# A change to a kernel

A Trainium2 kernel in raw Bass. Each change is traced through the code before it is run; then its result is given, and at the end why.

## The inputs

From the reference program:

~~~python
D_MODEL = 1024
BATCH = 1
SEQ = 1024
DEPTH = 1
DEC_BATCH = 8
DEC_SEQ = 8
PAST_LEN = 2048
PAGE_SIZE = 128
HEAD_DIM = 64
N_HEADS_ATTN = 8
N_KV_HEADS = 2
HEADS_PER_KV = N_HEADS_ATTN // N_KV_HEADS
D_ATTN = N_HEADS_ATTN * HEAD_DIM
D_KV = N_KV_HEADS * HEAD_DIM
N_BRANCH = 3
N_HEADS_RWKV = 8
D_RWKV = N_HEADS_RWKV * HEAD_DIM
D_MIX = D_ATTN + D_RWKV
ROT_DIM = HEAD_DIM // 4
ROPE_THETA = 500000.0
BLOCK_CMP = 32
STRIDE_CMP = 16
BLOCK_SLC = 64
N_SELECT = 16
N_LOCAL = 2
WINDOW = 512
QBLOCK = 128
RANK_W = 32
RANK_A = 32
RANK_G = 64
D_FF = 4 * D_MODEL
SHIFT_COLS = 3 * D_RWKV + RANK_W + RANK_A + RANK_G
IN_COLS = D_ATTN + 6 * D_KV + N_BRANCH * N_HEADS_ATTN + SHIFT_COLS
NORM_EPS = 1e-6
GN_EPS = 64e-5
NEG = -1e30
FORCED_SCORE = 1e9
kernel_name = 'nsa_rwkv7_hybrid_decode_step'
~~~

The reference program's inputs, by name, type and shape:

~~~text
x_prompt: float32 [1, 1024, 1024]
x_sample: float32 [8, 8, 1024]
cache_cmp_kv: float32 [1, 160, 128, 2, 2, 64]
cache_slc_kv: float32 [1, 160, 128, 2, 2, 64]
cache_win_kv: float32 [1, 8, 512, 2, 2, 64]
state_wkv: float32 [1, 8, 8, 64, 64]
state_shift: float32 [1, 8, 1664]
page_table: int32 [8, 16]
norm1_g: float32 [1, 1024]
w_in: float32 [1, 1024, 2968]
q_norm_g: float32 [1, 64]
k_norm_g: float32 [1, 3, 64]
gate_b: float32 [1, 24]
cmp_pe: float32 [1, 2, 32, 64]
cmp_w: float32 [1, 2, 32, 64, 64]
shift_mu: float32 [1, 1664]
w0: float32 [1, 512]
w2: float32 [1, 32, 512]
a0: float32 [1, 512]
a2: float32 [1, 32, 512]
vres0: float32 [0, 512]
vres2: float32 [0, 32, 512]
g2: float32 [1, 64, 512]
k_k: float32 [1, 512]
k_a: float32 [1, 512]
r_k: float32 [1, 8, 64]
lnx_w: float32 [1, 512]
lnx_b: float32 [1, 512]
w_out: float32 [1, 1024, 1024]
norm2_g: float32 [1, 1024]
w_up: float32 [1, 1024, 4096]
w_down: float32 [1, 4096, 1024]
~~~

## The kernel

This version passes the check below. Parts that the changes do not touch are left out, as marked.

~~~python
from contextlib import ExitStack
import math
import concourse.bass as bass
from concourse import mybir
F32 = mybir.dt.float32
I32 = mybir.dt.int32
ALU = mybir.AluOpType
ACT = mybir.ActivationFunctionType
AX = mybir.AxisListType
P = 128
D_MODEL, SEQ, DEC_B, DEC_T = 1024, 1024, 8, 8
PAST, PAGE, HD, HEADS, KVH = 2048, 128, 64, 8, 2
# ... lines 13 to 24 left out
TOK = SEQ + NS
RC = ZR // P
HP = 4
CH = 64
# ... lines 29 to 39 left out
def decode_trunk(nc, x_prompt, x_sample, cache_cmp_kv, cache_slc_kv, cache_win_kv, state_wkv, state_shift,
# ... lines 41 to 45 left out
    with ctx:
        sems = {}
        def sem(name):
            if name not in sems:
                sems[name] = ctx.enter_context(nc.semaphore(name))
            return sems[name]
# ... lines 52 to 62 left out
        def shaped(flat, *dims):
            names = "abcd"[:len(dims)]
            if len(dims) == 1:
                return flat
            return flat.rearrange(f"p ({' '.join(names)}) -> p {' '.join(names)}",
                                  **{n: d for n, d in zip(names, dims)})
        def shaped3(ap, b, c):
            return ap.rearrange("p a (b c) -> p a b c", b=b, c=c)
        def spread(ap, axis, n):
            v = ap.unsqueeze(axis)
            shape = list(v.shape)
            shape[axis] = n
            return v.broadcast_to(shape)
# ... lines 76 to 83 left out
        neg_one = sb("neg_one", CH)
        neg_onet = sb("neg_onet", CH)
# ... lines 86 to 123 left out
        FN = 21
# ... lines 125 to 129 left out
        ft = region(R0, FN, TOK)
        F_PR0, F_R, F_K, F_V, F_L, F_BK0 = 0, HP, 2 * HP, 3 * HP, 4 * HP, 4 * HP + 1
# ... lines 132 to 151 left out
        psum = ctx.enter_context(nc.psum_tensor("psum", [P, 4096], F32))[:, :]
        banks = [psum[:, 512 * i:512 * i + 512] for i in range(8)]
# ... lines 154 to 167 left out
        at = [W0]
# ... lines 169 to 172 left out
        def ring(*dims):
            return [work(*dims) for _ in range(3)]
        at[0] = WR0
        xsb = work(HP, CH)
        amt = work(2, HP, CH)
        wsb, nu, yc, bv = (work(HP, CH) for _ in range(4))
        sqy = wsb
        ystat = work(2, HP)
        st = work(HP, HD)
        atrb_r = ring(HP, 2, CH)
        gtrk_r = ring(HP, 2, CH)
# ... lines 184 to 190 stand in the diff
        sst = shaped3(ft[:, F_BK0:F_BK0 + HP, 0:512], DEC_B, HD)
        nub = shaped3(ft[:, F_BK0:F_BK0 + HP, 512:1024], DEC_B, HD)
        vb = shaped3(ft[:, F_K:F_K + HP, 512:1024], DEC_B, HD)
        pst = shaped(ft[:, F_V, 512:1024], HP, 2, CH)
        st_rows = shaped(ft[:, F_V, 0:512], HP, P)
        SBANK = (0, 1, 2, 4)
        def nlev(c):
            return len(LEVELS) if c < NCH else 2
# ... lines 199 to 204 stand in the diff
        vnew_flat = work(DEC_B * 2 * D_KV)
        vnew = shaped(vnew_flat, DEC_B, 2, D_KV)
        kc_all = work(1 + DEC_B, P)
        vc_all = work(1 + DEC_B, KVH, HD)
        ktp = work(2, TOK)
        qs = work(DEC_B, HG, DEC_T)
        gates = work(TILES, 3 * HEADS)
# ... lines 212 to 218 left out
        before = region(N0 - NBLK * NBLK, NBLK, NBLK)
# ... lines 220 to 223 left out
        at[0] = W1
# ... lines 225 to 229 left out
        pecol = shaped(ft[:, F_L, 0:4 * HSTR], 2, 2, HSTR)
        page_rows = [[rows_[:, slot + x, 0:SEQ] for x in range(HP)] for rows_, slot in ((ft, F_PR0), (mixed, 0), (ft, F_K))]
        by_head = [[ft[:, F_R + x, c0:c0 + 512] for x in range(HP)] for c0 in (512, 0)]
        at[0] = R0
# ... lines 234 to 236 left out
        at[0] = W1
# ... lines 238 to 241 left out
        at[0] = R0
# ... lines 243 to 254 left out
        at[0] = W1 - DEC_B // 2 * P
# ... lines 256 to 291 left out
        at[0] = TILES * D_MODEL + KT * D_MODEL
# ... lines 293 to 439 left out
            ss = [("S", n, s) for s in score_steps(n)] if n < NU else []
# ... lines 441 to 495 left out
        def linker(eng, name):
            count = [0]
            def mark(ins):
                count[0] += 1
                ins.then_inc(sem(name), 1)
                return count[0]
            def reach(value):
                eng.wait_ge(sem(name), value)
            def link(ins):
                reach(mark(ins))
            return link, mark, reach
        @block.sync
        def _(sp):
# ... lines 509 to 596 left out
            def load_pages(k, at_page):
                for n, number in at_page:
                    src = cache_cmp_kv[0, bass.ds(number, 1)].rearrange("o (c s) a g d -> (o c) (s a g d)", s=2)
                    t = n // 2
                    sp.dma_start(page_rows[k % 3][t // 2][HALVES[n % 2], 512 * (t % 2):512 * (t % 2) + 512], src).then_inc(sem(PAGES_IN[k % 3]), 16)
# ... lines 602 to 716 left out
        def _(pool):
            link, mark, reach = linker(pool, "pool_chain")
# ... lines 719 to 754 left out
            for h in range(2):
# ... lines 756 to 762 left out
                select(shaped(neg_onet[half, :], CH // 2, 2), ALU.is_equal, 0, 1, [[-2, CH // 2], [0, 2]])
# ... lines 764 to 772 left out
            for c in range(NCH + 1):
                pool.wait_ge(sem("rw_prod_sb"), 2 * c + 1)
                for i in range(nlev(c)):
# ... lines 776 to 778 left out
                    nc.gpsimd.tensor_tensor(amt[:, n % 2], atrb_r[c % 3][:, :, 0, :], spread(m_lev[:, i, :], 1, HP),
# ... lines 780 to 782 left out
            for hp in range(HP):
                ins = nc.gpsimd.tensor_tensor(vb[:, hp], spread(vtok_r[NCH % 3][:, hp, :], 1, DEC_B), spread(row_of, 2, HD), ALU.mult)
# ... lines 785 to 795 left out
            for u, s in steps_s:
# ... lines 797 to 800 left out
                if s == "c":
                    nc.gpsimd.tensor_tensor(pc_r[i % 2], pc_r[i % 2], spread(c8[:, 1, :], 2, NCMP_P), ALU.mult).then_inc(sem("pa_scp"), 1)
# ... lines 803 to 818 left out
        def _(act):
            link, mark, reach = linker(act, "act_chain")
# ... lines 821 to 823 left out
            def norm_rows(t):
# ... lines 825 to 830 left out
                nc.scalar.activation(xn[t % 2][0:n], xb[t][0:n], ACT.Copy,
# ... lines 832 to 837 left out
            def att_out(i):
                act.wait_ge(sem("proj"), i + 1)
                b = banks[2 + i % 3]
                if i < TILES:
                    n = rows(i)
                    nc.scalar.activation(za[0:n, i, D_MODEL:ZA], b[0:n, 0:NARROW], ACT.Copy).then_inc(sem("att_out"), 1)
                    return
                for h, half in enumerate(HALVES):
                    nc.scalar.activation(za[0:NS, PT, 0:512].rearrange("p (h g d) -> p g h d", g=KVH, d=HD)[:, h],
                                         b[half, 0:256].rearrange("p (h d) -> p h d", d=HD), ACT.Copy)
                    ins = nc.scalar.activation(za[0:NS, PT, 512 + 256 * h:768 + 256 * h], b[half, 256:512], ACT.Copy)
                ins.then_inc(sem("att_out"), 1)
            def rw_out(j):
# ... lines 851 to 856 left out
                if s < 2:
                    nc.scalar.activation(last_z[:, s, ch:ch + 1], src[:, w - 1:w], ACT.Copy)
                else:
                    nc.scalar.activation(last_cols[:, ch, DEC_B:], src[:, NP3 - 1:NP3], ACT.Copy)
                    nc.scalar.activation(last_cols[:, ch, 0:DEC_B], src[:, NP3 + DEC_T - 1::DEC_T], ACT.Copy)
                nc.scalar.activation(ft[:, SLOT[ch], a:a + w], src, ACT.Copy, scale=one_mu[:, ch:ch + 1]).then_inc(sem("scaled"), 1)
            def lora_act(s):
                a, w = SPANS[s]
                act.wait_ge(sem("lerped"), THIRDS_OF[s])
                xw, xg = ft[0:32, F_L, a:a + w], ft[64:128, F_L, a:a + w]
                ew = mark(nc.scalar.activation(xw, xw, ACT.Exp, scale=-2.0))
                eg = mark(nc.scalar.activation(xg, xg, ACT.Exp, scale=-1.0))
                reach(ew)
                lw = mark(nc.scalar.activation(xw, xw, ACT.Ln, bias=one_c[0:32]))
                reach(eg)
                lg = mark(nc.scalar.activation(xg, xg, ACT.Ln, bias=one_c[64:128]))
# ... lines 873 to 876 left out
            def f_square(u):
# ... lines 878 to 880 left out
                nc.scalar.activation(ft[:, F_PR0 + hp, a:a + w], ft[:, F_K + hp, a:a + w], ACT.Square,
                                     scale=kkv[:, hp:hp + 1]).then_inc(sem("f_sq"), 1)
            def f_gates(u):
# ... lines 884 to 889 left out
                ew = mark(nc.scalar.activation(sg_w[s], banks[5][:, 0:w], ACT.Exp, scale=-1.0, bias=nw0a0[:, hp:hp + 1]))
                nc.scalar.activation(sg_a[s], banks[6][:, 0:w], ACT.Exp, scale=-1.0, bias=nw0a0[:, HP + hp:HP + hp + 1]).then_inc(sem("f_ea"), 1)
                reach(ew)
                lw = mark(nc.scalar.activation(sg_w[s], sg_w[s], ACT.Ln, bias=one_c))
                act.wait_ge(sem("f_ea"), u + 1)
                la = mark(nc.scalar.activation(sg_a[s], sg_a[s], ACT.Ln, bias=one_c))
# ... lines 896 to 899 left out
            def f_rsqrt(u):
                hp, s = divmod(u, 3)
                a, w = SPANS[s]
                ss = ft[:, F_PR0 + hp, a:a + w]
# ... lines 904 to 906 left out
            def f_decay(u):
# ... lines 908 to 911 left out
                mark(nc.scalar.activation(dec_end[:, hp, e0:e0 + 8], sg_w[s][:, step - 1::step], ACT.Exp, scale=-KAPPA))
# ... lines 913 to 922 left out
            for z in range(O0):
# ... lines 924 to 926 left out
                nc.scalar.activation(t_sb, bank_of(1), ACT.Copy).then_inc(sem("mt"), 1)
# ... lines 928 to 947 left out
            for q in range(4):
                w = min(512, ZR - 512 * q)
                ins = nc.scalar.activation(shift_rows[0:DEC_B + 1, q // 2, 512 * (q % 2):512 * (q % 2) + w],
                                           banks[4 + q][0:DEC_B + 1, 0:w], ACT.Copy)
            ins.then_inc(once("shift_out")[0], 1)
            def f_act(c, k):
                r = c % 3
                if k == 1:
                    act.wait_ge(sem("rw_vt"), c + 1)
                    if c >= 3:
                        act.wait_ge(sem("rw_yo"), c - 2)
                    nc.scalar.activation(vtok_r[r], shaped(banks[2][:, 0:256], HP, CH), ACT.Copy)
                    nc.scalar.activation(gtok_r[r], shaped(banks[1][:, 256:512], HP, CH), ACT.Copy).then_inc(sem("rw_vgsb"), 1)
                if k == 8:
                    act.wait_ge(sem("rw_tok"), c + 1)
                    nc.scalar.activation(tokbk_r[r].rearrange("p a b c -> p (a b c)"), banks[0], ACT.Copy).then_inc(sem("rw_toksb"), 1)
            def l_act(c, k):
                i, odd = divmod(k, 2)
                if not odd and i < nlev(c):
                    act.wait_ge(sem("rw_x"), lev0(c) + i + 1)
                    nc.scalar.activation(xsb, shaped(banks[3][:, 0:256], HP, CH), ACT.Copy).then_inc(sem("rw_xsb"), 1)
            def y_act(c, k):
                if k == 1:
                    act.wait_ge(sem("rw_w"), c + 1)
                    nc.scalar.activation(wsb, shaped(banks[5][:, 0:256], HP, CH), ACT.Copy).then_inc(sem("rw_wsb"), 1)
                if k == 8:
                    act.wait_ge(sem("rw_var"), c + 1)
                    link(nc.scalar.activation(ystat[:, 1, :], ystat[:, 1, :], ACT.Ln, bias=gneps_c, scale=1.0 / HD))
                    nc.scalar.activation(ystat[:, 1, :], ystat[:, 1, :], ACT.Exp, scale=-0.5).then_inc(sem("rw_yrs"), 1)
            def o_act(c, k):
                if k == 3:
                    act.wait_ge(sem("rw_yt"), c + 1)
# ... lines 980 to 982 left out
                    for h in range(2):
                        ins = nc.scalar.activation(mixed[HALVES[h], HP:, CH * c:CH * c + CH], src[:, :, h, :], ACT.Copy)
                    ins.then_inc(sem("rw_mixed"), 1)
            def s0_act(n, k):
                b = n - 9
                if k == 7 and 0 <= b < DEC_B:
                    act.wait_ge(sem("s0_turned"), b + 1)
                    nc.scalar.activation(sst[:, :, b, :], shaped(banks[2][:, 256:512], HP, HD), ACT.Copy).then_inc(sem("s0_ready"), 1)
                if n == NCH + 1 and k == 6:
                    act.wait_ge(*once("rw_ps"))
                    nc.scalar.activation(pst.rearrange("p a b c -> p (a b c)"), banks[0], ACT.Copy).then_inc(once("rw_pssb")[0], 1)
                if n == NCH + 2 and k == 9:
                    for b in range(DEC_B):
                        act.wait_ge(sem("rw_sstate"), b + 1)
                        nc.scalar.activation(sst_rows[b][0:64], banks[b % 2][0:64, :], ACT.Copy).then_inc(sem("rw_sstate_rows"), 1)
                if n == NCH + 2 and k == 5:
                    act.wait_ge(*once("rw_pstate"))
                    nc.scalar.activation(st_rows[0:64], shaped(banks[7][0:64, :], HP, P), ACT.Copy).then_inc(once("rw_pstate_rows")[0], 1)
# ... lines 1001 to 1014 left out
            for f in range(5):
# ... lines 1016 to 1018 left out
                nc.scalar.activation(dst, src, ACT.Copy).then_inc(sem("kt_ready"), 1)
            def x_copy(k, a, x):
# ... lines 1021 to 1024 left out
                nc.scalar.activation(xt[a][:, :, :, 32 * x:32 * x + 32],
                                     shaped(banks[g % 4], KVH, 32, HSTR).rearrange("p k c s -> p s k c"), ACT.Copy).then_inc(sem("cm_x1"), 1)
            def kv_copy(k, a):
# ... lines 1028 to 1030 left out
                if a == 0:
                    ins = nc.scalar.activation(kc_all[:, u, 0:ncm], banks[6][:, 0:ncm], ACT.Copy)
                else:
                    ins = nc.scalar.activation(vc_all[0:ncm, u], shaped(banks[7][0:ncm, 0:P], KVH, HD), ACT.Copy)
                ins.then_inc(sem("cm_kv"), 1)
            def odd_pages(k, first):
# ... lines 1037 to 1043 left out
                for n, number in zip(ns, numbers):
                    src = cache_cmp_kv[0, bass.ds(number, 1)].rearrange("o (c s) a g d -> (o c) (s a g d)", s=2)
                    t = n // 2
                    act.dma_start(page_rows[k % 3][t // 2][HALVES[n % 2], 512 * (t % 2):512 * (t % 2) + 512], src).then_inc(sem(PAGES_IN[k % 3]), 16)
# ... lines 1048 to 1065 left out
            def q_copy(e):
# ... lines 1067 to 1070 left out
                nc.scalar.activation(qt[e[1] % 2], shaped(banks[5 + f % 2], HG, P), ACT.Copy, scale=HD ** -0.5).then_inc(sem("turn_out"), 1)
            def v_copy(e):
                f, st = turn_no[e], no_v[e[1], e[2]]
                p0 = NCMP_P if e[2] == "c" else P
                for g in range(KVH):
# ... lines 1076 to 1078 left out
                    nc.scalar.activation(ptb[2 * (st % 2) + g][0:p0], banks[5 + (f + g) % 2][0:p0], ACT.Copy).then_inc(sem("turn_out"), 1)
            def exp_strip(u, s, g):
# ... lines 1081 to 1091 left out
                nc.scalar.activation((pb_w if br else pb_s)[:, h, 0:w], psum[:, s0:s0 + w], ACT.Exp, bias=pmax[:, br, h:h + 1],
                                     accum_out=psum_[:, br, h:h + 1]).then_inc(sem("pa_p"), 1)
            def tile_out(i):
                act.wait_ge(sem("pa_o"), no_v[last_v(2 * i + 1)[1:]] + 1)
                nc.scalar.activation(mixed[:, 0:HP, i * P:(i + 1) * P], shaped(banks[7], HP, P), ACT.Copy).then_inc(sem("pa_evac"), 1)
# ... lines 1097 to 1111 left out
            nc.scalar.activation(qs.rearrange("p b h q -> p h b q"), shaped(banks[0][:, 0:HG * NS], HG, DEC_B, DEC_T),
                                 ACT.Copy, scale=HD ** -0.5).then_inc(once("sq_ready")[0], 1)
            def s_copy(kind, p_, j):
# ... lines 1115 to 1118 left out
                if kind == "t":
                    ins = nc.scalar.activation(ptn[0:DEC_T], shaped(b[0:DEC_T, 0:2 * P], 2, P), ACT.Copy)
                elif kind in "kw":
                    if kslot[e] >= 4:
                        act.wait_ge(sem("sg_k"), kslot[e] - 3)
                    ins = nc.scalar.activation(kt_r[kslot[e] % 4], b, ACT.Copy)
                else:
                    if pslot[e] >= 4:
                        act.wait_ge(sem("sg_o"), pslot[e] - 3)
                    ins = nc.scalar.activation(pt_r[pslot[e] % 4], shaped(b, 4, P), ACT.Copy)
# ... lines 1129 to 1156 left out
            for g in range(KVH):
                ins = nc.scalar.activation(mixed[HALVES[g], 0:HP, SEQ:].rearrange("p k (b q) -> p b k q", q=DEC_T),
                                           src[:, :, g, :, :], ACT.Copy)
            ins.then_inc(once("att_all_done")[0], 1)
            def hidden_norm(t):
# ... lines 1162 to 1172 left out
                nc.scalar.activation(hb[0:n], y[0:n, t, :], ACT.Copy, scale=stat[0:n, t:t + 1]).then_inc(sem("hn_ready"), 1)
# ... lines 1174 to 1177 left out
            for z, (g, kind, i) in list(enumerate(PAIRS))[O0:]:
# ... lines 1179 to 1185 left out
                nc.scalar.activation(t_sb, bank_of(1), ACT.Copy).then_inc(sem("mt"), 1)
                if kind == "out":
                    hidden_norm((1, 2, 4)[z - O0])
                    hidden_norm((3, 5, 7)[z - O0])
                    if z == M0 - 1:
                        hidden_norm(6)
                        hidden_norm(PT)
                        nc.scalar.activation(y[HALVES[1], PT, 0:512], y[0:NS, PT, 512:], ACT.Copy).then_inc(once("h_folded")[0], 1)
# ... lines 1194 to 1200 left out
                if i == 0:
                    act.wait_ge(sem("ms_pe"), 3 * g + 1)
                    nc.scalar.activation(xs_sb, banks[7], ACT.Copy).then_inc(sem("ms_act"), 1)
# ... lines 1204 to 1208 left out
        def _(pe):
            def mm(out, lhsT, rhs, start=True, stop=True):
                return nc.tensor.matmul(out, lhsT, rhs, start=start, stop=stop)
# ... lines 1212 to 1255 left out
                        pe.wait_ge(sem("sums"), sums("att", i))
                elif kind == "out":
                    if p == 7:
                        pe.wait_ge(sem("sums"), sums("out_w", 3))
# ... lines 1260 to 1262 left out
                            pe.wait_ge(sem("sums"), sums("out_w", t))
# ... lines 1264 to 1267 left out
                        pe.wait_ge(sem("sums"), sums("up", g, i) if z > M0 else sums("rows", 2))
# ... lines 1269 to 1274 left out
                        pe.wait_ge(sem("sums"), sums("act", g, i))
# ... lines 1276 to 1299 left out
            def att_group(i):
# ... lines 1301 to 1309 left out
                else:
                    pe.wait_ge(sem("w_in1"), 32)
                    for c in range(2):
                        for k in range(KT):
                            for h, half in enumerate(HALVES):
# ... lines 1315 to 1331 left out
            def f_mats(u):
# ... lines 1333 to 1341 left out
                mm(banks[7][:, 0:w], block_ones, ft[:, F_PR0 + hp, a:a + w])
                if hp == 0:
                    pe.wait_ge(sem("lora_done"), s + 1)
                for q in range(2):
                    ins = mm(banks[5 + q][:, 0:w], lora[32 * q:32 * q + 32, hp * P:(hp + 1) * P],
                             ft[32 * q:32 * q + 32, F_L, a:a + w])
                ins.then_inc(sem("f_mm"), 1)
            def f_bonus(u):
                hp, s = divmod(u, 3)
                pe.wait_ge(sem("f_rkk"), u + 1)
                for q, c in enumerate(chunks_of(s)):
                    for h in HALVES:
# ... lines 1354 to 1385 left out
            def f_pe(c, k):
                cc = slice(CH * c, CH * c + CH)
                if k == (8 if c > 0 else 0):
                    if c > 0:
                        pe.wait_ge(sem("rw_prod_sb"), 2 * c)
# ... lines 1391 to 1393 left out
                    for hp in range(HP):
                        for h in HALVES:
                            mm(banks[2][h, hp * CH:(hp + 1) * CH], ft[h, F_V + hp, cc], ident[h, h])
                    for i, h in enumerate(HALVES):
                        ins = mm(shaped(banks[1][h, 256:512], HP, CH), ft[64:128, F_L, cc],
                                 shaped(lora[64:128, :], HP, 2, HD)[:, :, i, :])
                    ins.then_inc(sem("rw_vt"), 1)
            def p_pe(c, k):
                cc = slice(CH * c, CH * c + CH)
                if k in (2, 3):
                    if k == 2:
                        pe.wait_ge(sem("rw_vgsb"), c + 1)
                        if c > 0:
                            pe.wait_ge(sem("rw_toksb"), c)
                        else:
                            pe.wait_ge(*once("bonus_out"))
                    for hp in ((0, 1) if k == 2 else (2, 3)):
                        for h in HALVES:
# ... lines 1412 to 1421 stand in the diff
                        for h in HALVES:
                            for q, slot in enumerate((F_BK0, F_K)):
                                ins = mm(banks[0][h, (q * HP + hp) * CH:(q * HP + hp + 1) * CH], ft[h, slot + hp, cc], ident[h, h])
                    if k == 7:
                        ins.then_inc(sem("rw_tok"), 1)
            def l_pe(c, k):
                tu = tu_r[c % 3]
                i, odd = divmod(k, 2)
                if i >= nlev(c):
                    return
                n = lev0(c) + i
                if not odd:
                    pe.wait_ge(sem("rw_amt"), n + 1)
                    if i == 0:
                        pe.wait_ge(sem("rw_ti"), c + 1)
# ... lines 1437 to 1444 stand in the diff
                        pe.wait_ge(*once("shift_out"))
                    pe.wait_ge(sem("rw_xsb"), n + 1)
# ... lines 1447 to 1456 stand in the diff
                tu, atrb, gtrk, tokbk, vtok = (x[r] for x in (tu_r, atrb_r, gtrk_r, tokbk_r, vtok_r))
                a = CH * c
                if k == 0:
                    if c == NCH:
                        pe.wait_ge(*once("rw_pssb"))
                        pe.wait_ge(sem("rw_st"), NCH)
                    elif c > 0:
                        pe.wait_ge(sem("rw_st"), c)
# ... lines 1465 to 1472 stand in the diff
                                mm(out, pst[h, hp, 0, :], ident[h, h], True, False)
                            ins = mm(out, gtrk[h, hp, 0, :], vtok[h, hp, :], False, True)
                    ins.then_inc(sem("rw_w"), 1)
                if k == 1:
                    pe.wait_ge(sem("rw_wsb"), c + 1)
# ... lines 1478 to 1485 stand in the diff
                        for hp, q in enumerate(SBANK):
                            for h in HALVES:
                                mm(banks[q][h, :], tokbk[h, 1, hp, :], vb[h, hp, :, :].rearrange("p a b -> p (a b)"), True, False)
                if k == 4:
                    pe.wait_ge(sem("rw_nu"), c + 1)
                    if c > 0:
                        pe.wait_ge(sem("rw_var"), c)
                    if c < NCH:
                        for hp in range(HP):
                            for h in HALVES:
                                out = banks[6][h, hp * CH:(hp + 1) * CH]
                                mm(out, tokbk[h, 0, hp, :], nu[h, hp, :], True, False)
                                ins = mm(out, tokbk[h, 1, hp, :], vtok[h, hp, :], False, True)
                    else:
                        for hp, q in enumerate(SBANK):
                            for h in HALVES:
                                ins = mm(banks[q][h, :], tokbk[h, 0, hp, :], nub[h, hp, :, :].rearrange("p a b -> p (a b)"), False, True)
                if k == 5:
                    for hp in range(HP):
                        for h in HALVES:
                            out = banks[6][h, 256 + hp * CH:256 + (hp + 1) * CH]
                            if c < NCH:
                                mm(out, ft[h, F_R + hp, a:a + CH], st[h, hp, :], True, False)
                            else:
                                mm(out, pst[h, hp, 1, :], ident[h, h], True, False)
                            mm(out, atrb[h, hp, 1, :], nu[h, hp, :], False, False)
# ... lines 1512 to 1525 left out
            def s0_pe(n, k):
                b = n - 9
                if k == 6 and 0 <= b < DEC_B:
                    if b % 4 == 0:
                        pe.wait_ge(sem(S0_IN[b // 4]), 16 * 4)
                    pe.wait_ge(sem("rw_prod_sb"), 2 * n + 2)
# ... lines 1532 to 1535 left out
                if n == NCH + 1 and k == 5:
                    pe.wait_ge(sem("s0_ready"), DEC_B)
                    pe.wait_ge(sem("rw_toksb"), NCH + 1)
                    for b in range(DEC_B):
                        for hp in range(HP):
                            for h in HALVES:
# ... lines 1542 to 1615 left out
            def cm_select(k, a):
# ... lines 1617 to 1620 left out
                for g in range(KVH):
                    for i in range(2):
                        shifted, part = ycmp[:, a, g, i:i + n], ident[:, HD * i:HD * i + HD]
                        if a == 0:
                            ins = mm(banks[6][HALVES[g], 0:n], part, shifted, i == 0, i == 1)
# ... lines 1626 to 1659 left out
            def scores(u, s):
# ... lines 1661 to 1667 left out
                if s == "c":
                    for hh in range(HG):
                        for g, half in enumerate(HALVES):
                            c0 = s0[g] + hh * NCMP_P
                            ins = mm(psum[:, c0:c0 + NCMP_P], qt[i % 2][half, hh, :], kc_all[half, 0, 0:NCMP_P])
                elif not two_pieces(x):
                    br, hh = s
                    ks = key_tiles(i, br)
                    for g, half in enumerate(HALVES):
                        ins = mm(psum[:, s0[g]:s0[g] + P * len(ks)], qt[i % 2][half, hh, :], ktp[half, br, ks[0] * P:(ks[-1] + 1) * P])
                else:
                    br, hh = s
                    for piece in (1, 0):
                        ks = piece_tiles(u, s)[piece]
                        score_banks_free(x, {piece_at(x, g)[piece] // 512 for g in range(KVH)})
                        for g, half in enumerate(HALVES):
                            out = psum[:, piece_at(x, g)[piece]:piece_at(x, g)[piece] + P * len(ks)]
# ... lines 1685 to 1933 left out
        def _(dve):
            link, mark, reach = linker(dve, "dve_chain")
            yc_at, t0_at, kkn_at, kka_at = {}, {}, {}, {}
            tt, ts_, stt = nc.vector.tensor_tensor, nc.vector.tensor_scalar, nc.vector.scalar_tensor_tensor
# ... lines 1938 to 1957 left out
            def right_sums(t, b):
# ... lines 1959 to 1961 left out
                return tt(t[3], t[1], b[1][0], ALU.subtract)
            def att_weight_sum(n):
# ... lines 1964 to 1967 left out
                    dve.wait_ge(sem("sums"), sums("att_w", 1))
                if n == 4:
                    dve.wait_ge(sem("sums"), sums("att_w", 2))
                left, right = {3: (b22, b12), 1: (b12, b11), 2: (b22, t_att[0]), 4: (t_att[1], b21)}[n]
                tt(t_att[n - 1], left, right, ALU.subtract).then_inc(sem("sums"), 1)
# ... lines 1973 to 1975 left out
            for t in range(TILES):
                n = rows(t)
                for half in range(2):
                    dve.wait_ge(sem("xn_turned"), 2 * t + half + 1)
                    src = shaped(banks[half], 4, P)[:, :, 0:n]
                    tt(nt[:, 4 * half:4 * half + 4, t * P:t * P + n], src,
                       spread(g1[:, 4 * half:4 * half + 4], 2, n), ALU.mult).then_inc(sem("nt_out"), 1)
# ... lines 1983 to 1988 left out
            ts_(kav[:, 1, :], kav[:, 0, :], -1.0, 1.0, ALU.mult, ALU.add)
            ts_(one_mu, mu, -1.0, 1.0, ALU.mult, ALU.add)
            ts_(nw0a0, w0a0, -1.0, None, ALU.mult)
            ts_(kkv15, kkv, 2.0 ** 15, None, ALU.mult).then_inc(once("rw_consts")[0], 1)
# ... lines 1993 to 2000 left out
            def head_sums(t):
# ... lines 2002 to 2010 left out
                sqa_at = mark(tt(sq_a[0:n], heads, heads, ALU.mult))
                sqb_at = mark(tt(sq_b[0:n], keys, keys, ALU.mult))
# ... lines 2013 to 2018 left out
            def head_scale(t):
# ... lines 2020 to 2023 left out
                gq_at = mark(tt(heads, heads, spread(gq[0:n], 1, HEADS), ALU.mult))
                gk_at = mark(tt(keys, keys, spread(gk[0:n], 2, KVH), ALU.mult))
                dve.wait_ge(sem("head_rs"), t + 1)
                reach(gq_at)
                rq_at = mark(tt(heads, heads, spread(rsq, 2, HD), ALU.mult))
                reach(gk_at)
                rk_at = mark(tt(keys, keys, spread(rsk, 3, HD), ALU.mult))
                qa, qb, ka, kb = ra[0:n], rb[0:n], rka[0:n], rkb[0:n]
                def over_keys(v):
                    return spread(spread(v, 1, KVH), 1, 3)
                reach(rq_at)
                tt(qa, heads[:, :, 0:ROT], spread(cos, 1, HEADS), ALU.mult)
                tt(qb[:, :, 0:8], heads[:, :, 8:16], spread(sin[:, 0:8], 1, HEADS), ALU.mult)
                tq_at = mark(tt(qb[:, :, 8:16], heads[:, :, 0:8], spread(sin[:, 8:16], 1, HEADS), ALU.mult))
# ... lines 2038 to 2040 left out
                tk_at = mark(tt(kb[:, :, :, 8:16], keys[:, :, :, 0:8], over_keys(sin[:, 8:16]), ALU.mult))
# ... lines 2042 to 2045 left out
            def lerp(j):
# ... lines 2047 to 2049 left out
                z, m = ft[:, SLOT[ch], a:a + w], mu[:, ch:ch + 1]
# ... lines 2051 to 2060 left out
            def lora_dve(s):
                a, w = SPANS[s]
                xw = ft[0:32, F_L, a:a + w]
                dve.wait_ge(sem("lora_sw"), s + 1)
                dve.wait_ge(sem("lora_sg"), s + 1)
                ts_(xw, xw, 2.0, -1.0, ALU.mult, ALU.add).then_inc(sem("lora_done"), 1)
            def f_max(u):
# ... lines 2068 to 2070 left out
                ts_(ft[:, F_PR0 + hp, a:a + w], banks[7][:, 0:w], 1e-24, None, ALU.max).then_inc(sem("f_mx"), 1)
            def f_scan(u):
# ... lines 2073 to 2078 left out
                key = ft[:, F_PR0 + hp, a:a + w]
                kkn_at[u] = mark(stt(key, ft[:, F_K + hp, a:a + w], kkv15[:, hp:hp + 1], key, ALU.mult, ALU.mult))
            def f_keys(u):
                hp, s = divmod(u, 3)
                a, w = SPANS[s]
                r, k, key, bk0 = (ft[:, f + hp, a:a + w] for f in (F_R, F_K, F_PR0, F_BK0))
                dve.wait_ge(sem("f_sa"), u + 1)
                reach(kkn_at[u])
                kka_at[u] = mark(tt(bk0, sg_a[s], key, ALU.mult))
                link(ts_(sg_a[s], sg_a[s], kav[:, 0, hp:hp + 1], kav[:, 1, hp:hp + 1], ALU.mult, ALU.add))
                link(tt(k, k, sg_a[s], ALU.mult))
                tt(sg_a[s], r, k, ALU.mult).then_inc(sem("f_rkk"), 1)
            def f_scaled(u):
                hp, s = divmod(u, 3)
                a, w = SPANS[s]
                r, k, key, bk0 = (ft[:, f + hp, a:a + w] for f in (F_R, F_K, F_PR0, F_BK0))
# ... lines 2095 to 2098 left out
                tt(bk0, bk0, sg_w[s], ALU.mult)
# ... lines 2100 to 2103 left out
            for z in range(O0):
# ... lines 2105 to 2121 left out
                tt(c21, by_group(u3), by_group(bank_of(4)), ALU.subtract).then_inc(sem("c21"), 1)
# ... lines 2123 to 2154 left out
            dve.wait_ge(sem("f_bo"), UNITS)
            nc.vector.tensor_copy(bonus, shaped(banks[0][:, 0:HP * (NCH + 1)], NCH + 1, HP)).then_inc(once("bonus_out")[0], 1)
            dve.wait_ge(*once("bonus_out"))
            nc.vector.memset(st, 0.0).then_inc(once("rw_st0")[0], 1)
            def f_dve(c, k):
                smp, r = int(c == NCH), c % 3
                atrb, gtrk, tu = atrb_r[r], gtrk_r[r], tu_r[r]
                msk = spread(m_t[:, smp].rearrange("p a b -> p (a b)"), 1, HP)
# ... lines 2163 to 2172 stand in the diff
                    flat = tu.rearrange("p a b c -> p (a b) c")
                    tt(flat, flat, spread(eye2, 1, 2 * HP), ALU.add).then_inc(sem("rw_ti"), 1)
            def l_dve(c, k):
                tu = tu_r[c % 3]
                i, odd = divmod(k, 2)
                if not odd or i >= nlev(c):
                    return
# ... lines 2180 to 2197 stand in the diff
                        ins.then_inc(sem("rw_nu"), 1)
                if k == 5:
                    dve.wait_ge(sem("rw_y"), c + 1)
                    if smp:
                        for hp, q in enumerate(SBANK):
                            link(tt(sst[:, hp], sst[:, hp], shaped(banks[q], DEC_B, HD), ALU.add))
                            end = dec_end[:, hp, NCH:]
                            ins = tt(sst[:, hp], sst[:, hp], spread(end, 2, HD), ALU.mult)
                        ins.then_inc(sem("rw_st"), 1)
                    else:
                        link(tt(st, st, shaped(banks[6][:, 0:256], HP, HD), ALU.add))
                        tt(st, st, spread(dec_end[:, :, c], 2, HD), ALU.mult).then_inc(sem("rw_st"), 1)
                if k == 6:
                    link(nc.vector.tensor_reduce(ystat[:, 0, :], y, AX.X, ALU.add))
                    link(ts_(ystat[:, 0, :], ystat[:, 0, :], 1.0 / HD, None, ALU.mult))
                    if c > 0:
                        dve.wait_ge(sem("rw_yt"), c)
                    yc_at["c", c] = mark(tt(yc, y, spread(ystat[:, 0, :], 2, HD), ALU.subtract))
# ... lines 2216 to 2219 left out
                if k == 8:
                    yc_at["w", c] = mark(tt(yc, yc, lnw, ALU.mult))
                    yc_at["v", c] = mark(tt(bv, vtok_r[r], spread(bonus[:, c, :], 2, HD), ALU.mult))
                if k == 9:
                    reach(yc_at["v", c])
                    yc_at["b", c] = mark(tt(bv, bv, lnb, ALU.add))
            def o_dve(c, k):
                if k == 0:
                    dve.wait_ge(sem("rw_yrs"), c + 1)
                    reach(yc_at["w", c])
                    link(tt(yc, yc, spread(ystat[:, 1, :], 2, HD), ALU.mult))
# ... lines 2231 to 2273 left out
            for j, (k, a) in enumerate(CHALF):
# ... lines 2275 to 2283 left out
                ts_(ycmp[:, a, :, 0:n], shaped(banks[4 + a][:, 0:KVH * n], KVH, n), pebias[:, a:a + 1], None, ALU.add).then_inc(sem("cm_y"), 1)
                if j == 2:
                    dve.wait_ge(*once("egates"))
                    link(ts_(gates[:, 0:PT], gates[:, 0:PT], 1.0, None, ALU.add))
                    link(ts_(gates[0:NS, PT], gates[0:NS, PT], 1.0, None, ALU.add))
# ... lines 2289 to 2293 left out
            def strip_max(u, s):
# ... lines 2295 to 2298 left out
                if s == "c":
# ... lines 2300 to 2302 left out
                    for g in range(KVH):
                        sc = shaped(psum[:, s0[g]:s0[g] + HG * NCMP_P], HG, NCMP_P)
                        ins = tt(pc[:, HG * g:HG * (g + 1)], sc, spread(cmp_add[:, i, :], 1, HG), ALU.add)
# ... lines 2306 to 2308 left out
                    tt(pc, pc, spread(c8[:, 0, :], 2, NCMP_P), ALU.subtract).then_inc(sem("pa_max"), 1)
# ... lines 2310 to 2312 left out
                if two_pieces(x):
                    masked = edge_causal.rearrange("p a b -> p (a b)") if edge_step(u, s) else causal_add
                    for g in range(KVH):
                        end = piece_at(x, g)[1] + P * len(piece_tiles(u, s)[1])
                        part = psum[:, end - masked.shape[1]:end]
# ... lines 2318 to 2320 left out
                else:
                    ends = shaped(psum[:, s0[0]:s0[0] + 1024], 2, 512)[:, :, w - P:w]
                    link(tt(ends, ends, spread(causal_add, 1, 2), ALU.add))
                for g in range(KVH):
                    h = head_of(hh, g)
                    nc.vector.tensor_reduce(pmax[:, br, h:h + 1], psum[:, s0[g]:s0[g] + w], AX.X, ALU.max, negate=True).then_inc(sem("pa_max"), 1)
            def strip_weights(u, s):
                i, kind = UNITS_A[u]
                x = no_s[u, s]
                if s == "c":
# ... lines 2331 to 2334 left out
                    summed = mark(nc.vector.tensor_reduce(c8[:, 1, :], pc, AX.X, ALU.add))
# ... lines 2336 to 2338 left out
                    stt(pc, spread(cmp_add[:, i, :], 1, HEADS), 0.0, pc, ALU.is_equal, ALU.mult).then_inc(sem("pa_w"), 1)
# ... lines 2340 to 2342 left out
                for g in range(KVH):
# ... lines 2344 to 2348 left out
                    else:
                        link(nc.vector.reciprocal(total, total))
                        ins = ts_(pb_s[:, h, 0:w], pb_s[:, h, 0:w], total, gates[:, i, 3 * h + 1:3 * h + 2], ALU.mult, ALU.mult)
# ... lines 2352 to 2364 left out
            for p_ in range(DEC_B // 2):
                link(tt(gtmp, banks[1][:, p_ * P:p_ * P + 3 * HEADS].rearrange("p (h r) -> p r h", r=3), spread(row_of, 1, 3), ALU.mult))
                link(nc.vector.tensor_reduce(gs[:, p_, :], gtmp, AX.X, ALU.add))
            link(nc.vector.memset(pcs, 0.0))
            def s_choose(p_):
# ... lines 2370 to 2374 left out
                ts_(pcs[:, 1:1 + NCMP], pcs[:, 1:1 + NCMP], st6[:, 1:2], None, ALU.mult).then_inc(sem("sc_pn"), 1)
# ... lines 2376 to 2387 left out
                mark(tt(big, spread(imp, 1, NBLK), spread(imp, 2, NBLK), ALU.is_gt))
                link(tt(eq, spread(imp, 1, NBLK), spread(imp, 2, NBLK), ALU.is_equal))
# ... lines 2390 to 2392 left out
                link(ts_(imp, imp, float(NSEL), 1.0, ALU.is_lt, ALU.subtract))
                link(ts_(imp, imp, -NEG, None, ALU.mult))
            def s_mask(p_):
# ... lines 2396 to 2400 left out
                for q in range(4):
                    tt(shaped(s[:, 512 * q:512 * q + 512], 8, SLC), shaped(banks[q], 8, SLC),
                       spread(imp[:, 8 * q:8 * q + 8], 2, SLC), ALU.add).then_inc(sem("ss_add"), 1)
# ... lines 2404 to 2435 left out
                right_sums(t, b).then_inc(sem("sums"), 1)
# ... lines 2437 to 2446 left out
            def n2_out(t, half):
                n = rows(t)
                dve.wait_ge(sem("h_turned"), 2 * normed(t) + half + 1)
                tt(mixed[:, 4 * half:4 * half + 4, t * P:t * P + n], shaped(turn_bank_of(t, half), 4, P)[:, :, 0:n],
                   spread(g2n[:, 4 * half:4 * half + 4], 2, n), ALU.mult).then_inc(sem("n2_out"), 1)
            def out_weight_sum(n):
                b11, b12, b21, b22 = (moved("out", r, c) for r in (1, 2) for c in (1, 2))
                if n == 2:
                    dve.wait_ge(sem("sums"), sums("out_w", 1))
                if n == 4:
                    dve.wait_ge(sem("sums"), sums("out_w", 2))
                left, right = {3: (b22, b12), 1: (b12, b11), 2: (b22, t_out[0]), 4: (t_out[1], b21)}[n]
                tt(t_out[n - 1], left, right, ALU.subtract).then_inc(sem("sums"), 1)
            def hidden_rows(t):
# ... lines 2461 to 2463 left out
                tt(y[:, t, :], psum[:, c0:c0 + 1024], y[:, t, :], ALU.add).then_inc(sem("h_ready"), 1)
# ... lines 2465 to 2476 left out
            for z, (g, kind, i) in list(enumerate(PAIRS))[O0:]:
# ... lines 2478 to 2495 left out
                if kind == "up":
# ... lines 2497 to 2500 left out
                    tt(c21, u3, bank_of(4), ALU.subtract).then_inc(sem("c21"), 1)
# ... lines 2502 to 2523 left out
                tt(c21, c21, bank_of(4), ALU.subtract).then_inc(sem("c21"), 1)
# ... lines 2525 to 2600 left out
~~~

## The check

Each version is built for the chip and then run in the instruction-level simulator with its race detector on. The run must end, and the outputs must be finite and agree with the reference within bounds. A version can fail by a data race, a semaphore race, a deadlock, NaN or inf, wrong values, a read of memory that it has not written, or a refusal by the build. The simulator fills memory that was never written with NaN and refuses most reads of bytes that still belong to an earlier tile. The race detector takes semaphore waits and drains, with what follows from them, as order. Queue order serves between TensorE's matmuls and transposes, except in the row-tile case below; on another engine it does not order a compute instruction's write after an earlier compute instruction's read, whatever the distance. It also counts as data races, when nothing orders them, two engines on one PSUM bank and 32-partition quadrant, reads included; two matmuls from different row tiles of one tiling mode into one bank and quadrant; and two Pool instructions in which different Q7 cores both read or both write the same 16 partitions, the cores being counted from each operand's start partition. A wait on an engine's compute instruction covers its earlier compute instructions. Most reads of SBUF or PSUM bytes last written under another tensor's name are refused, padding included.

## Change 1, to the kernel above

~~~diff
--- before.py
+++ after.py
@@ -184,7 +184,7 @@
         vtok_r = ring(HP, CH)
         gtok_r = ring(HP, CH)
         tokbk_r = ring(2, HP, CH)
-        tu_r = ring(HP, 2, CH)
+        tu_r = ring(2, HP, CH)
         assert at[0] <= N0 + HP * TOK, (at, N0 + HP * TOK)
         s0raw = [ft[:, (F_K if b < 4 else F_R) + b % 4, 0:512] for b in range(DEC_B)]
         sst_rows = s0raw
@@ -199,6 +199,9 @@
         def lev0(c):
             return len(LEVELS) * c
         HALVES = (slice(0, 64), slice(64, 128))
+        CROSSED = ((HALVES[0], HALVES[1]), (HALVES[1], HALVES[0]))
+        inv_step = psum[:, 3 * 512 + 256:4 * 512 + 256]
+        inv_u, inv_t = inv_step[:, 0:256], inv_step[:, 256:512]
         def prs(h, hp, a, w):
             return ft[h, F_PR0 + hp:F_R + hp + 1:HP, a:a + w]
         at[0] = W0
@@ -1412,10 +1415,16 @@
                             both = prs(h, hp, CH * c, CH)
                             bk0, bk1 = ft[h, F_BK0 + hp, cc], ft[h, F_K + hp, cc]
                             mm(shaped(banks[0][h, hp * P:(hp + 1) * P], 2, CH), bk0, both)
-                            mm(shaped(banks[1][h, hp * P:(hp + 1) * P], 2, CH), bk1, both)
-                            ins = mm(banks[2][h, hp * CH:(hp + 1) * CH], ft[h, F_PR0 + hp, cc], bk0)
+                            ins = mm(shaped(banks[1][h, hp * P:(hp + 1) * P], 2, CH), bk1, both)
                     if k == 3:
                         ins.then_inc(sem("rw_prod"), 1)
+                if k == 4:
+                    for hp in range(HP):
+                        for h, other in CROSSED:
+                            pr, bk0 = ft[h, F_PR0 + hp, cc], ft[h, F_BK0 + hp, cc]
+                            mm(banks[2][h, hp * CH:(hp + 1) * CH], pr, bk0)
+                            ins = mm(banks[5][other, 256 + hp * CH:256 + (hp + 1) * CH], bk0, pr)
+                    ins.then_inc(sem("rw_ab"), 1)
                 if k in (6, 7):
                     pe.wait_ge(sem("rw_prod_sb"), 2 * c + 1)
                     for hp in ((0,) if k == 6 else (1, 2, 3)):
@@ -1437,8 +1446,8 @@
                     else:
                         pe.wait_ge(sem("rw_t"), n)
                     for hp in range(HP):
-                        for h in HALVES:
-                            ins = mm(banks[3][h, hp * CH:(hp + 1) * CH], amt[h, n % 2, hp, :], tu[h, hp, 0, :])
+                        for h, other in CROSSED:
+                            ins = mm(banks[3][other, hp * CH:(hp + 1) * CH], amt[h, n % 2, hp, :], tu[h, 1, hp, :])
                     ins.then_inc(sem("rw_x"), 1)
                 else:
                     if n == 0:
@@ -1447,10 +1456,10 @@
                     if n > 0 and i == 0:
                         pe.wait_ge(sem("rw_t"), n)
                     for hp in range(HP):
-                        for h in HALVES:
+                        for h, other in CROSSED:
                             if i < nlev(c) - 1:
-                                mm(banks[4][h, hp * P:hp * P + CH], tu[h, hp, 1, :], xsb[h, hp, :])
-                            ins = mm(banks[4][h, hp * P + CH:(hp + 1) * P], xsb[h, hp, :], tu[h, hp, 1, :])
+                                mm(inv_t[h, hp * CH:(hp + 1) * CH], tu[other, 0, hp, :], xsb[other, hp, :])
+                            ins = mm(inv_u[other, hp * CH:(hp + 1) * CH], xsb[other, hp, :], tu[other, 0, hp, :])
                     ins.then_inc(sem("rw_tx"), 1)
             def y_pe(c, k):
                 r = c % 3
@@ -1465,8 +1474,8 @@
                     else:
                         pe.wait_ge(*once("rw_st0"))
                     for hp in range(HP):
-                        for h in HALVES:
-                            out = banks[5][h, hp * CH:(hp + 1) * CH]
+                        for h, other in CROSSED:
+                            out = banks[5][other, hp * CH:(hp + 1) * CH]
                             if c < NCH:
                                 mm(out, ft[h, F_PR0 + hp, a:a + CH], st[h, hp, :], True, False)
                             else:
@@ -1478,8 +1487,8 @@
                     pe.wait_ge(sem("rw_t"), lev0(c) + nlev(c))
                     pe.wait_ge(sem("rw_toksb"), c + 1)
                     for hp in range(HP):
-                        for h in HALVES:
-                            ins = mm(banks[5][h, 256 + hp * CH:256 + (hp + 1) * CH], tu[h, hp, 1, :], wsb[h, hp, :])
+                        for h, other in CROSSED:
+                            ins = mm(banks[5][h, hp * CH:(hp + 1) * CH], tu[other, 0, hp, :], wsb[other, hp, :])
                     ins.then_inc(sem("rw_uu"), 1)
                     if c == NCH:
                         pe.wait_ge(*once("rw_vb"))
@@ -2163,10 +2172,10 @@
                 if k == 4:
                     dve.wait_ge(sem("rw_prod"), c + 1)
                     tt(atrb.rearrange("p a b c -> p a (b c)"), shaped(banks[0], HP, P), msk, ALU.mult).then_inc(sem("rw_prod_sb"), 1)
-                    tt(tu[:, :, 0, :], shaped(banks[2][:, 0:256], HP, CH), spread(neg_one, 1, HP), ALU.mult)
                 if k == 5:
-                    dve.wait_ge(sem("rw_prod_sb"), 2 * c + 1)
-                    t0_at[c] = mark(tt(tu[:, :, 1, :], atrb[:, :, 0, :], spread(neg_onet, 1, HP), ALU.mult))
+                    dve.wait_ge(sem("rw_ab"), c + 1)
+                    tt(tu[:, 1], shaped(banks[2][:, 0:256], HP, CH), spread(neg_one, 1, HP), ALU.mult)
+                    t0_at[c] = mark(tt(tu[:, 0], shaped(banks[5][:, 256:512], HP, CH), spread(neg_onet, 1, HP), ALU.mult))
                     tt(gtrk.rearrange("p a b c -> p a (b c)"), shaped(banks[1], HP, P), msk, ALU.mult).then_inc(sem("rw_prod_sb"), 1)
                 if k == 7:
                     reach(t0_at[c])
@@ -2180,18 +2189,18 @@
                 dve.wait_ge(sem("rw_tx"), lev0(c) + i + 1)
                 if i < nlev(c) - 1:
                     flat = tu.rearrange("p a b c -> p (a b c)")
-                    tt(flat, flat, banks[4], ALU.subtract).then_inc(sem("rw_t"), 1)
+                    tt(flat, flat, inv_step, ALU.subtract).then_inc(sem("rw_t"), 1)
                 else:
-                    tt(tu[:, :, 1, :], tu[:, :, 1, :], shaped(banks[4], HP, 2, CH)[:, :, 1, :], ALU.subtract).then_inc(sem("rw_t"), 1)
+                    tt(tu[:, 0], tu[:, 0], shaped(inv_u, HP, CH), ALU.subtract).then_inc(sem("rw_t"), 1)
             def y_dve(c, k):
                 smp, r = int(c == NCH), c % 3
                 y = shaped(banks[6][:, 256:512], HP, HD)
                 if k == 2:
                     dve.wait_ge(sem("rw_uu"), c + 1)
                     if not smp:
-                        ts_(nu, shaped(banks[5][:, 256:512], HP, CH), -1.0, None, ALU.mult).then_inc(sem("rw_nu"), 1)
+                        ts_(nu, shaped(banks[5][:, 0:256], HP, CH), -1.0, None, ALU.mult).then_inc(sem("rw_nu"), 1)
                     else:
-                        link(ts_(nu, shaped(banks[5][:, 256:512], HP, CH), -1.0, None, ALU.mult))
+                        link(ts_(nu, shaped(banks[5][:, 0:256], HP, CH), -1.0, None, ALU.mult))
                         for hp in range(HP):
                             rowm = spread(row_of, 2, HD)
                             ins = tt(nub[:, hp], spread(nu[:, hp, :], 1, DEC_B), rowm, ALU.mult)
~~~

### Trace

1. The hunks, in order.
- `tu_r` becomes `ring(2, HP, CH)`: same 512 columns per slot, new axis order.
- `CROSSED`, `inv_step` (PSUM columns 1792 to 2303), `inv_u` (bank 3, 256:512) and `inv_t` (bank 4, 0:256) are added.
- `p_pe`: the bank 2 product leaves k 2/3; a new k == 4 writes bank 2 0:256 and bank 5 256:512 and increments `rw_ab`.
- `l_pe` even: X goes crossed into bank 3 0:256, reading `tu[h, 1]`.
- `l_pe` odd: bank 4 is replaced by `inv_t` and `inv_u`.
- `y_pe` k 0: W goes crossed into bank 5 0:256. Next step: the result moves to bank 5 0:256.
- `f_dve` k 4/5: both halves of `tu` are built at k 5 from banks 2 and 5 after `rw_ab`.
- `l_dve`: subtracts `inv_step` or `inv_u`. `y_dve`: `nu` reads bank 5 0:256.

2. Shapes. `tu` flattened is columns 0:256 for index 0 and 256:512 for index 1. `inv_step` is `inv_u` then `inv_t`, so index 0 loses `inv_u` and index 1 loses `inv_t`. The eye add views `tu` as 2*HP blocks of CH; both views hold. The VectorE operand crosses from bank 3 into bank 4; the Trainium skill's advanced details say trn2 allows one instruction to read several PSUM banks. Each matmul output stays in one bank: bank 3 256:512 or bank 4 0:256. Legal.

3. Halves. For head half h, `banks[5][other]` receives bk0ᵀ·pr, so `tu[other, 0]` holds the transposed factor and `tu[h, 1]` the plain one. X uses `amt[h]` and `tu[h, 1]`, both on h, and lands on other. `xsb[other]` meets `tu[other, 0]`: both operands on other. `inv_t` goes to h and `inv_u` to other, matching `tu[h, 1]` and `tu[other, 0]`. W lands on other, `wsb[other]` meets `tu[other, 0]`, and the result returns to h, where `nu[h]` is expected. The old code masked `atrb` by `msk` and then by `neg_onet`; the new masks the raw product by `neg_onet`. It has 2-by-2 blocks by its `[[-2, CH // 2], [0, 2]]` select; its other lines are left out. The algebra is consistent.

4. Bank 5 at the start: does `p_pe(0, 4)` write while ScalarE still reads bank 5 for `shift_rows`? At k 2 TensorE waits `rw_vgsb` >= 1, which ScalarE increments in `f_act`, defined and called after the shift copies. A wait on an engine's compute instruction covers that engine's earlier compute instructions. Closed by `pe.wait_ge(sem("rw_vgsb"), c + 1)`.

5. Stage offsets. `s0_pe` at trip n waits `rw_prod_sb` 2n+2, so f and p of chunk n run in trip n. `pst` is copied at n = NCH+1, k 6, and `y_pe(NCH, 0)` waits for it, so y of chunk c runs in trip c+2. The 3-slot ring of `tu` fits l in trip c+1. `neg_onet` begins from 2-row blocks and the sample chunk, with DEC_T 8, has 2 levels (to 4, to 8); CH 64 then needs 4, 8, 16, 32, 64: 5 levels, k 0 to 9.

6. Bank 5 in a middle trip n = c: `y_pe(c-2, 1)` writes bank 5 0:256 and `y_dve(c-2, 2)` reads it for `nu`. `p_pe(c, 4)` writes the same bank, both halves, with no wait of its own. `l_pe(c-1, 4)` waits `rw_t` for the update that VectorE issues at k 3, which would cover the `nu` read if l stands before p in the trip. `y_pe(c-2, 4)` waits `rw_nu` too. The caller's order is left out, so this stays undecided. The next W is safe after `f_pe(c+1, 8)`, which waits `rw_prod_sb` 2c+2, incremented after the bank 5 read. TensorE row mapping in bank 5 is crossed in all three writers, so no quadrant takes two row tiles there.

7. Bank 3 inside a chunk. X(n) for i > 0 waits `rw_t` >= n, which follows the VectorE read of `inv_u`. `inv_u` waits `rw_xsb` >= n+1, so X has completed and ScalarE has read it. The row tiles differ (X is h to other, `inv_u` is other to other), but these semaphores separate them. Closed for i > 0.

8. Bank 3 across chunks: does X of level 0 wait for the preceding chunk's last `inv_u`? For i == 0 the printed waits are `pe.wait_ge(sem("rw_amt"), n + 1)` and `pe.wait_ge(sem("rw_ti"), c + 1)`; `rw_t` >= n stands only in the else. Take c = 1, n = 5.
- The last level of chunk 0 is n = 4: TensorE writes `inv_u` at trip 1, k 9, and VectorE runs `tt(tu[:, 0], tu[:, 0], shaped(inv_u, HP, CH), ALU.subtract)`, reading bank 3 on all quadrants, then brings `rw_t` to 5.
- `l_pe(1, 0)` at trip 2, k 0 writes `banks[3][other, ...]`, all four quadrants over both halves.
- `rw_ti` reached 2 at `f_dve(1, 7)`, trip 1, k 7, before the k 9 subtract. It does not cover it.
- `rw_amt` is Pool's: `amt` comes from `atrb`, and its slot n % 2 = 1 was last read by X at n = 3. The unprinted Pool wait could at most be expected to concern X, not T.

9. Other cover for that read. `y_pe(0, 1)` waits `rw_t` >= lev0(0)+5 = 5, but at trip 2, k 1, after `l_pe(1, 0)`. `y_pe(0, 0)` waits only `rw_st0`. For later chunks `y_pe(c-1, 0)` waits `rw_st` c-1, incremented by `y_dve` at k 5 of the preceding trip, also before k 9. `f_pe(c+1, 8)` waits for the k 5 products. The odd branch still says `if n > 0 and i == 0: pe.wait_ge(sem("rw_t"), n)`, one step later: it guarded bank 4 when the inverse products lived only there. Before the change X touched bank 3, read by ScalarE alone, and `rw_xsb` sufficed.

10. The same place on TensorE alone: `inv_u` of n = 4 (row tile other to half other) is followed by X of n = 5 (row tile h to half other), in bank 3. No printed wait between them implies `rw_tx` 5. The Trainium skill's PSUM page says different row tiles may not access one bank at once and software must synchronise; queue order does not serve there. The columns differ, but its rule is by bank and quadrant, not address, and VectorE's read collides in the same way.

11. Remaining places. Bank 2 at k 4 follows the `rw_vgsb` wait of k 2, and `s0_pe` at k 6 waits `rw_prod_sb` 2n+2, after the bank 2 read. `tokbk` in bank 0 still waits `rw_prod_sb` 2c+1. `rw_prod_sb` still rises twice per chunk. `rw_ab` rises once per chunk and VectorE waits c+1; TensorE issues k 4 with no wait on VectorE's k 5, so no cycle appears. The sample's SBANK use of bank 4 follows the `rw_t` wait.

12. Weighing. The values agree on paper and no deadlock appears. Moving `inv_u` into bank 3 makes the first X of each later chunk race with the preceding chunk's last VectorE read and with its last `inv_u` matmuls. The caller loops are unprinted and could hold an ordering wait, but none printed reaches it. The bank 5 question of step 6 is a weaker second. The forecast is a PSUM bank conflict between TensorE and VectorE, or between row tiles, in bank 3 at the chunk boundary.

Verdict before the run: it fails with a data race (chance of passing: 17 in 100).

### Result

The version failed with a data race.

~~~text
PsumBankConflict: PSUM bank conflict (core 0): PE WRITE(psum) and the earlier PE WRITE(psum) both use PSUM bank 3, partitions 64-95, and nothing orders them: the earlier instruction is PE instruction #1035 and engine PE is only synchronized with PE instructions through #1018. PSUM collision: two Tensor Engine matmuls from different row tiles (stationary operands at SBUF partitions 64 and 0, tiling mode 64x64) write the same PSUM bank quadrant (partitions 64-127 and 64-127) without ordering. The PE array runs different row tiles of one tiling mode concurrently; on trn2 this is NRT error 1004 (PSUM_COLLISION) at 4 or more fp32 columns per matmul and silently wrong sums at 1-2 columns.
Prior Instruction I-6499 :  PE Matmult out=[dt.float32@psum_set+264128:[[4096, 64], [1, 64]]] in=[dt.float32@arena_set+3168736:[[48840, 64], [1, 64]], dt.float32@arena_set+3160536:[[48840, 64], [1, 64]]] start_tensor_calc=True stop_tensor_calc=True tile_size=(64, 64) tile_position=(64, 64) 
Current Instruction I-6503 :  PE Matmult wait:S[rw_ti]>=2 out=[dt.float32@psum_set+263680:[[4096, 64], [1, 64]]] in=[dt.float32@arena_set+43552:[[48840, 64], [1, 64]], dt.float32@arena_set+35096:[[48840, 64], [1, 64]]] start_tensor_calc=True stop_tensor_calc=True tile_size=(64, 64) tile_position=(0, 64) 
~~~

## Trying a fix

Step 10 names the collision: earlier I-6499, tile (64, 64), is the last `inv_u`; current I-6503, tile (0, 64), is X, waiting only `rw_ti` >= 2. Adding `rw_t` >= n there also orders step 8's read. An `rw_nu` wait settles step 6's bank 5 doubt.

~~~diff
--- before.py
+++ after.py
@@ -1420,4 +1420,6 @@
                         ins.then_inc(sem("rw_prod"), 1)
                 if k == 4:
+                    if c > 1:
+                        pe.wait_ge(sem("rw_nu"), c - 1)
                     for hp in range(HP):
                         for h, other in CROSSED:
@@ -1444,5 +1446,5 @@
                     if i == 0:
                         pe.wait_ge(sem("rw_ti"), c + 1)
-                    else:
+                    if n > 0:
                         pe.wait_ge(sem("rw_t"), n)
                     for hp in range(HP):
~~~

`rw_t` >= n follows the preceding subtract, which itself waited for `rw_tx`, so both the `inv_u` matmuls and VectorE's bank 3 read finish before X. The awaited increments belong to earlier stages: k 9 of the preceding trip, and k 2 for `rw_nu`, so no cycle appears. No space or count changes. The remaining risk is a hidden fault in unprinted users of bank 3 or a wrong mask after crossing; a pass is likelier than not. Chance of passing: 84 in 100.

The patched version passed the check.

The run confirms that the `rw_t` wait orders X after the last `inv_u` and its read. That cures the fault and gives up X's overlap with the preceding subtract. "waiting only `rw_ti` >= 2" is false: X also waits `rw_amt` >= 6. I-6499 is not the last `inv_u` but the last into partitions 64 to 127: in the order of `CROSSED`, the one into partitions 0 to 63 follows it. The trips that the try argues from rest on the left-out callers. The `rw_nu` hunk, tested by no run alone, is redundant if `l_pe` precedes `p_pe`, a left-out order; the odd branch's `rw_t` wait is now redundant.

## Why change 1 failed

The rule comes from the message and from the Trainium skill's PSUM page: different row tiles of one tiling mode must not write one PSUM bank and quadrant unordered, and disjoint columns do not help.

In the passing kernel the inverse products lay in bank 4, and bank 3's X ran h to h, so one row tile wrote each half and queue order between matmuls served.

A run on a chip would be at risk: the message gives error 1004 at 4 or more fp32 columns per matmul, and these matmuls have 64. This kernel on a chip was not run.

The trace in hindsight. Step 10 decided it: the two row tiles of bank 3 at the chunk boundary. Step 8 found the missing `rw_t` wait and the VectorE collision, which the run did not report; the patched version supplies that wait at i == 0.

Step 5 is false in "f and p of chunk n run in trip n": `f_pe` of chunk n > 0 must run a trip earlier. `p_pe` at k 2 waits `rw_vgsb` c + 1, which needs the `rw_vt` that `f_pe` raises at k 8 on the same queue. The finding does not rest on it.

Step 5's five levels and step 6's bank 5 order rested on left-out lines. The patched version adds a wait in bank 5, so its pass does not tell whether the change alone was ordered there.

To carry over. When a product moves into a PSUM bank that another matmul already uses, compare the row tiles and every reader, and check the first iteration of the next chunk, where the wait may name a different semaphore than in the inner levels.
